# A change to a kernel

A Trainium2 kernel in Tile. Each change is traced through the code before it is run; then its result is given, and at the end why.

## The inputs

From the reference program:

~~~python
D_MODEL = 1024
BATCH = 1
SEQ = 1024
DEPTH = 1
GRID_W = 64
CTX_LEN = 256
D_HYENA = D_MODEL // 2
SHORT_CONV = 3
FILTER_BANDS = 16
FILTER_EMB = 1 + 2 * FILTER_BANDS
FILTER_ORDER = 64
DECAY_TARGET = 1e-2
FAST_DECAY_PCT = 0.3
SLOW_DECAY_PCT = 1.5
HEAD_DIM = 64
D_ATTN = D_MODEL // 2
N_HEADS = D_ATTN // HEAD_DIM
N_KV_HEADS = N_HEADS // 4
GQA_GROUP = N_HEADS // N_KV_HEADS
D_KV = N_KV_HEADS * HEAD_DIM
WINDOW = 128
BLOCK = 128
NB_SIDE = WINDOW // BLOCK
KEYS_PER_BLOCK = (2 * NB_SIDE + 1) * BLOCK
ROPE_BASE = 10000.0
NEG_INF = -1e30
N_BRANCHES = 2
IN_SPLITS = (3 * D_HYENA, 3 * D_HYENA + D_ATTN, 3 * D_HYENA + D_ATTN + D_KV, 3 * D_HYENA + D_ATTN + 2 * D_KV)
IN_COLS = IN_SPLITS[-1] + N_BRANCHES * D_MODEL
N_GROUPS = 4
EXPERTS_PER_GROUP = 4
N_EXPERTS = N_GROUPS * EXPERTS_PER_GROUP
TOP_K = 2
D_EXPERT = D_MODEL // 4
LN_EPS = 1e-5
DEEPNORM_ALPHA = (2.0 * DEPTH) ** 0.25
DEEPNORM_BETA = (8.0 * DEPTH) ** -0.25
~~~

The reference program's inputs, by name, type and shape:

~~~text
x: float32 [1, 1024, 1024]
c: float32 [1, 1024]
ctx: float32 [1, 256, 1024]
c_ctx: float32 [1024]
ada_w: float32 [1, 1024, 6144]
ada_b: float32 [1, 6144]
w_in: float32 [1, 1024, 4352]
hy_conv_w: float32 [1, 3, 1, 1536]
hy_conv_b: float32 [1, 1536]
hy_w1: float32 [1, 33, 64]
hy_b1: float32 [1, 64]
hy_w2: float32 [1, 64, 64]
hy_b2: float32 [1, 64]
hy_w3: float32 [1, 64, 64]
hy_b3: float32 [1, 64]
hy_w4: float32 [1, 64, 1024]
hy_freq: float32 [1, 64]
hy_bias: float32 [1, 512]
attn_sinks: float32 [1, 8]
w_branch_hy: float32 [1, 512, 1024]
w_branch_attn: float32 [1, 512, 1024]
w_out: float32 [1, 1024, 1024]
ln1_g: float32 [1, 1024]
ln1_b: float32 [1, 1024]
w_group: float32 [1, 1024, 4]
b_group: float32 [1, 4]
w_router: float32 [1, 1024, 16]
b_router: float32 [1, 16]
w_gate_e: float32 [1, 16, 1024, 256]
w_up_e: float32 [1, 16, 1024, 256]
w_down_e: float32 [1, 16, 256, 1024]
ln2_g: float32 [1, 1024]
ln2_b: float32 [1, 1024]
~~~

## The kernel

This version passes the check below. Parts that the changes do not touch are left out, as marked.

~~~python
import math
import numpy as np
from contextlib import ExitStack
import concourse.bass as bass
import concourse.tile as tile
from concourse import mybir
F32 = mybir.dt.float32
F32R = mybir.dt.float32r
BF16 = mybir.dt.bfloat16
I32 = mybir.dt.int32
AF = mybir.ActivationFunctionType
OP = mybir.AluOpType
# ... lines 13 to 15 left out
P = 128
D = 1024
L = 1024
NT = 8
# ... lines 20 to 39 left out
PI = math.pi
# ... lines 41 to 54 left out
def _packed(phi):
    t = np.arange(128)
    th = 2 * PI * np.arange(65) / 128 if phi == 0 else (PI + 2 * PI * np.arange(64)) / 128
    C, S = np.cos(np.outer(t, th)), np.sin(np.outer(t, th))
    V, Vs, Ha, Hb = (np.zeros((128, 128)) for _ in range(4))
# ... lines 60 to 70 left out
def _constants():
# ... lines 72 to 76 left out
    for i, phi in enumerate(LEAF_PHI):
        th = (phi + 2 * PI * t) / 128
        ang = np.outer(t, th)
        for s, m in enumerate((np.cos(ang), np.sin(ang), -np.sin(ang))):
# ... lines 81 to 83 left out
        for s, m in enumerate((np.concatenate([gr, gi], 1), np.concatenate([-gi, gr], 1))):
# ... lines 85 to 88 left out
    for i, phi in enumerate((0, PI)):
        V, Vs, Ha, Hb, G = _packed(phi)
        for s, m in enumerate((V, Vs, Ha, Hb)):
            pf[:, i, 0, s], pf[:, i, 1, s] = _hl(m)
        G = G / 16
# ... lines 94 to 135 left out
def _arrays(inp):
# ... lines 137 to 156 left out
    for i, n in enumerate(("hy_w2", "hy_w3")):
# ... lines 158 to 182 left out
def lead(main, fill):
    debt = 0.0
    for want in main:
        debt += want
        while debt > 0:
            c = next(fill, None)
            if c is None:
# ... lines 190 to 193 left out
def both(a, b, na, nb):
    st = [[a, na, 0], [b, nb, 0]]
    while st:
        st.sort(key=lambda s: s[2] / s[1])
        x = next(st[0][0], None)
        if x is None:
# ... lines 200 to 203 left out
def run(g):
    for _ in g:
        pass
class K:
# ... lines 208 to 213 left out
    def mm3(self, ps, whi, wlo, xhi, xlo, first, last):
        mm = self.nc.tensor.matmul
        mm(ps, whi, xhi, start=first, stop=False)
        mm(ps, whi, xlo, start=False, stop=False)
        mm(ps, wlo, xhi, start=False, stop=last)
    def stats(self, pool, src, nm):
# ... lines 220 to 225 left out
        rs = pool.tile([P, 1], F32, name="rs" + nm, tag="rs")
        self.root = nc.scalar.activation(rs, mv[:, 1:2], AF.Sqrt, bias=self.eps)
        nc.vector.reciprocal(rs, rs)
        return mv[:, 0:1], rs
    def stats_act(self, pool, src, nm):
# ... lines 231 to 237 left out
        rs = self.sml.tile([P, 1], F32, name="rs" + nm, tag="rs")
        nc.scalar.activation(rs, s[:, 3:4], AF.Sqrt, bias=self.eps, scale=1.0 / D)
        nc.vector.reciprocal(rs, rs)
        return s[:, 1:2], rs
    def build(self):
        tc, nc, A = self.tc, self.nc, self.A
        with ExitStack() as es:
            cst = es.enter_context(tc.tile_pool(name="cst", bufs=1, reuse_waits="tile"))
            self.dram = es.enter_context(tc.tile_pool(name="dram", bufs=1, space=DRAM, reuse_waits="tile"))
            self.sml = es.enter_context(tc.tile_pool(name="sml", bufs=4, reuse_waits="tile"))
            small = cst.tile([P, 292], F32, name="small")
            nc.scalar.dma_start(small, A["k_small"])
            self.ident = small[:, :128]
# ... lines 251 to 278 left out
            wes, hes = ExitStack(), ExitStack()
            self.wp = wes.enter_context(tc.tile_pool(name="wp", bufs=2, side="right", reuse_waits="tile"))
            wi, wb = A["w_in"], A["w_br"]
            order = [16, 17, 12, 13, 14, 15] + [j + c for c in range(4) for j in (4, 8, 0)] + list(range(18, 34))
            self.w_list = [(wi[j], f"i{j}") for j in order] + [(wb[j], f"b{j}") for j in range(8)]
            self.w_ready, self.pj_bufs = [], None
            hp = hes.enter_context(right("hT"))
            self.hT = [[hp.tile([P, 1024], F32R, name=f"hT{s}{k}") for k in range(KD)] for s in range(2)]
            cps = ExitStack()
            cp = cps.enter_context(right("cT"))
            self.cT = [[cp.tile([P, 2, 256], F32R, name=f"cT{s}{k}") for k in range(4)] for s in range(2)]
            pjs = ExitStack()
            self.pjp = pjs.enter_context(tc.tile_pool(name="pjp", bufs=3, space=PSUM, reuse_waits="tile"))
            kvs = ExitStack()
            self.kvp = kvs.enter_context(tc.tile_pool(name="kvp", bufs=1, reuse_waits="tile"))
            self.phase_start()
            with tc.tile_pool(name="att", bufs=1, reuse_waits="tile") as at:
# ... lines 296 to 303 left out
    def phase_start(self):
        tc, nc, A = self.tc, self.nc, self.A
        with ExitStack() as es:
            sb = es.enter_context(tc.tile_pool(name="st_sb", bufs=2, reuse_waits="tile"))
            ps = es.enter_context(tc.tile_pool(name="st_ps", bufs=2, space=PSUM, reuse_waits="tile"))
# ... lines 309 to 318 left out
            def fetch(i):
                for j in range(2):
                    w = aw[i, j] = sb.tile([P, 8, 256], F32, name=f"aw{i}{j}", tag="aw", bufs=AW)
                    c0 = j * 1024 + i * 256
                    for h in range(2 if (i, j) == (0, 0) else 1):
                        r = slice(h * 512, (h + 1) * 512) if (i, j) == (0, 0) else slice(0, 1024)
# ... lines 325 to 358 left out
            def turned(i):
                pc = self.pjp.tile([P, 2, 2, 2], F32, name="pc", tag="pj", bufs=3)
                for j in range(2):
                    for h in range(2):
                        nc.tensor.transpose(pc[:, j, h], mrow[i][:, j, h * P:(h + 1) * P], self.ident[:2, :2])
                for j in range(2):
                    o = slice(8 * j + 2 * i, 8 * j + 2 * i + 2)
                    nc.vector.tensor_add(ad[:, o], pc[:, j], bias[:, o])
            def block(k, g):
                pt = ps.tile([P, 512], F32, name="pt", tag="pt", bufs=3)
                for i in range(4):
                    nc.tensor.transpose(pt[:, i * P:(i + 1) * P], xn[4 * g + i][:, k * P:(k + 1) * P], self.ident)
                return pt
            def out(k, g, pt):
                gs = slice(g * 512, (g + 1) * 512)
                self.mod_split(sb, pt, ad, k, 0, self.hT[0][k][:, gs], self.hT[1][k][:, gs])
            def context(k):
                pt = ps.tile([P, 512], F32, name="pt", tag="pt", bufs=3)
                for kk in range(2):
                    for i in range(2):
                        o = kk * 256 + i * P
                        nc.tensor.transpose(pt[:, o:o + P], cn[i][:, (2 * k + kk) * P:(2 * k + kk + 1) * P], self.ident)
# ... lines 381 to 460 left out
        nc.scalar.activation(t, pt, AF.Identity, bias=ad[:, k, c:c + 1], scale=ad[:, 8 + k, c:c + 1])
# ... lines 462 to 494 left out
    def load_w(self, src, nm):
# ... lines 496 to 502 left out
        self.w_ready.append((hi, lo))
# ... lines 504 to 514 left out
    def proj(self, pp, cb, ctx=None):
# ... lines 516 to 527 left out
        if ctx is not None:
# ... lines 529 to 534 left out
    def att_tiles(self, at):
        self.kk = [[at.tile([P, 1280], F32R, name=f"kk{s}{v}") for v in range(2)] for s in range(2)]
        self.vst = at.tile([P, 10, 2, P], F32R, name="vst")
        self.qs = [at.tile([P, 1024], F32R, name=f"qs{h}") for h in range(8)]
    def phase_qkv(self, cps):
        tc, nc, A = self.tc, self.nc, self.A
        with ExitStack() as es:
            sb = es.enter_context(tc.tile_pool(name="qk_sb", bufs=1, reuse_waits="tile"))
            pp = es.enter_context(tc.tile_pool(name="qk_ps", bufs=3, space=PSUM, reuse_waits="tile"))
# ... lines 544 to 557 left out
            for v in range(2):
                for o in range(2):
                    src = kb[v * 64:(v + 1) * 64]
                    own, hi, lo = slice(v * 64, v * 64 + 64), self.kk[0][v], self.kk[1][v]
                    dst = own if o == 0 else slice(64 - v * 64, 128 - v * 64)
# ... lines 563 to 566 left out
                          lambda g, ps: nc.scalar.activation(vb[:, g * 512:(g + 1) * 512], ps, AF.Copy),
                          lambda ps: nc.scalar.activation(vb[:, 1024:], ps, AF.Copy)))
            for t0 in range(0, 10, 4):
                n = min(4, 10 - t0)
                pt = pp.tile([P, 4, 2, 64], F32, name="vtp", tag="pt", bufs=2)
                for i in range(n):
                    nc.tensor.transpose(pt[:, i].rearrange("p v c -> p (v c)"), vb[:, (t0 + i) * P:(t0 + i + 1) * P],
                                        self.ident)
                hi, lo = self.vst[:, t0:t0 + n, :, :64], self.vst[:, t0:t0 + n, :, 64:]
                nc.scalar.activation(hi, pt[:, :n], AF.Copy)
                nc.vector.tensor_sub(lo, pt[:, :n], hi.bitcast(F32))
            cps.close()
            def queries():
                for c in range(4):
                    qb = sb.tile([P, 1024], F32, name=f"qb{c}", tag="qb", bufs=2)
                    yield from self.proj(self.pjp, lambda g, ps: nc.scalar.activation(qb[:, g * 512:(g + 1) * 512], ps, AF.Copy))
                    rotate(qb)
                    for v in range(2):
                        own, oth = slice(v * 64, v * 64 + 64), slice(64 - v * 64, 128 - v * 64)
                        q = self.qs[2 * c + v]
                        nc.scalar.activation(q[own], qb[own], AF.Copy, scale=0.125)
                        nc.vector.scalar_tensor_tensor(q[oth], qb[own], 0.125, q[own].bitcast(F32), op0=OP.mult,
                                                       op1=OP.subtract)
            T2 = lambda n: sb.tile([P, 2, 256], F32, name=n, tag="mr", bufs=5)
            weave((queries(), 32), (self.mod_rows(self.pjp, T2, dict(tag="pj", bufs=3), MOD_Q), 1 + 9 * len(MOD_Q)))
    def mod_rows(self, pp, T2, ptag, parts):
        nc, A = self.nc, self.A
        for i in parts:
            acc = T2("ac").rearrange("p a b -> p (a b)")
            c0 = 2048 + i * 512
            nc.gpsimd.memset(acc, 0.0)
            nc.sync.dma_start(acc[0:1], A["ada_b2"][:, i * 512:(i + 1) * 512])
            for k in range(KD):
                w = T2("aw2").rearrange("p a b -> p (a b)")
                nc.sync.dma_start(w, A["ada_w"][k * P:(k + 1) * P, c0:c0 + 512])
                nc.vector.scalar_tensor_tensor(acc, w, self.silc[:, k:k + 1], acc, op0=OP.mult, op1=OP.add)
                yield
            p1 = pp.tile([1, 512], F32, name="p1", **ptag)
            nc.tensor.matmul(p1, self.onec, acc, start=True, stop=True)
            nc.scalar.activation(acc[0:1], p1, AF.Identity, bias=1.0 if i // 2 == 2 else 0.0)
            nc.sync.dma_start(self.d_row[i // 2:i // 2 + 1, i % 2 * 512:i % 2 * 512 + 512], acc[0:1])
            yield
    def conv_all(self, pp, sb):
        nc, A, cols = self.nc, self.A, self.cols
        def conv(j):
            u = sb.tile([P, 1026], F32, name=f"u{j}", tag="u", bufs=1)
            o = sb.tile([P, 1024], F32, name=f"o{j}", tag="o", bufs=3)
            nc.gpsimd.memset(u[:, 0:1], 0.0)
            nc.gpsimd.memset(u[:, 1025:1026], 0.0)
            w = [cols[:, 32 + 12 * i + j:33 + 12 * i + j] for i in range(4)]
            def cb(g, ps):
                nc.scalar.activation(u[:, 1 + g * 512:1 + (g + 1) * 512], ps, AF.Copy)
                nc.scalar.activation(o[:, g * 512:(g + 1) * 512], ps, AF.Identity, bias=w[3], scale=w[1])
            yield from self.proj(pp, cb)
            nc.vector.scalar_tensor_tensor(o, u[:, 0:1024], w[0], o, op0=OP.mult, op1=OP.add)
            nc.vector.scalar_tensor_tensor(o, u[:, 2:1026], w[2], o, op0=OP.mult, op1=OP.add)
            return o
        for c in range(4):
            x1 = yield from conv(4 + c)
            v = yield from conv(8 + c)
            nc.vector.tensor_mul(v, v, x1)
            nc.sync.dma_start(self.d_v[c], v)
            x0 = yield from conv(c)
            nc.sync.dma_start(self.d_x0[c], x0)
    def gates(self, pp, sb, js):
        nc = self.nc
        for j in js:
            def cb(g, ps, j=j):
                o = sb.tile([P, 512], F32, name="go", tag="go", bufs=1)
                nc.scalar.activation(o, ps, AF.Sigmoid)
                nc.sync.dma_start(self.d_gate[j][:, g * 512:(g + 1) * 512], o)
            yield from self.proj(pp, cb)
    def phase_att(self):
        tc, nc, A = self.tc, self.nc, self.A
        with ExitStack() as es:
            sb = es.enter_context(tc.tile_pool(name="at_sb", bufs=2, reuse_waits="tile"))
            pp = es.enter_context(tc.tile_pool(name="at_ps", bufs=2, space=PSUM, reuse_waits="tile"))
            mk = sb.tile([P, 1920], BF16, name="mk", bufs=1)
            nc.gpsimd.dma_start(mk, A["k_mask"])
            def fill():
                yield from self.conv_all(pp, sb)
            weave((self.attend(pp, sb, mk), 66), (fill(), 96))
    def attend(self, pp, sb, mk):
        nc = self.nc
        st = {}
        def scores(i):
            c, n = divmod(i, 8)
            k0 = max(n - 1, 0) * P
            W = min(n + 2, 8) * P - k0
            kv = c // 2
            sp = pp.tile([P, 1536], F32, name="sp", tag="sp", bufs=1)
            for a in range(2):
                win = sp[:, 512 - W:512] if a == 0 else sp[:, 1024:1024 + W]
                ctx = sp[:, 512:768] if a == 0 else sp[:, 768:1024]
                q = self.qs[2 * c + a][:, n * P:(n + 1) * P]
                for dst, src in ((win, slice(k0, k0 + W)), (ctx, slice(1024, 1280))):
                    for s in range(2):
                        nc.tensor.matmul(dst, q, self.kk[s][kv][:, src], start=(s == 0), stop=(s == 1))
            p = sb.tile([P, 2, 640], F32, name="p", tag="p", bufs=3)
            m = sb.tile([P, 8], F32, name="m", tag="m", bufs=4)
            T = W + 256
            h0 = 2 * c
            for a in range(2):
                src = sp[:, 512 - W:768] if a == 0 else sp[:, 768:1024 + W]
                if a == 0:
                    o = 384 if n == 0 else 896 if n == 7 else 256
                else:
                    o = 1408 if n == 0 else 0
                nc.vector.tensor_tensor_reduce(p[:, a, :T], src, mk[:, o:o + T], 1.0, self.sink[:, h0 + a:h0 + a + 1],
                                               OP.add, OP.max, m[:, a:a + 1])
            nc.vector.tensor_scalar(m[:, 2:4], m[:, 0:2], -1.0, None, op0=OP.mult)
            nc.vector.tensor_sub(m[:, 4:6], self.sink[:, h0:h0 + 2], m[:, 0:2])
            for a in range(2):
                nc.scalar.activation(p[:, a, :T], p[:, a, :T], AF.Exp, bias=m[:, 2 + a:3 + a], accum_out=m[:, 6 + a:7 + a])
            nc.scalar.activation(m[:, 4:6], m[:, 4:6], AF.Exp)
            nc.vector.tensor_add(m[:, 6:8], m[:, 6:8], m[:, 4:6])
            nc.vector.reciprocal(m[:, 6:8], m[:, 6:8])
            for a in range(2):
                nc.vector.tensor_scalar(p[:, a, :T], p[:, a, :T], m[:, 6 + a:7 + a], None, op0=OP.mult)
            st[i] = (p, k0, W)
        def values(i):
            c, n = divmod(i, 8)
            kv = c // 2
            p, k0, W = st.pop(i)
            nw = W // P
            ch = [(j * P, 256 + j * P, k0 // P + j) for j in range(nw)] + [(W + j * P, j * P, 8 + j) for j in range(2)]
            po = pp.tile([P, 256], F32, name="po", tag="po", bufs=1)
            first = True
            for j0 in range(0, len(ch), 2):
                g = ch[j0:j0 + 2]
                pt = pp.tile([P, 512], F32, name="pt", tag="pt", bufs=2)
                for i2, cc in enumerate(g):
                    for a in range(2):
                        o = i2 * 256 + a * P
                        nc.tensor.transpose(pt[:, o:o + P], p[:, a, cc[a]:cc[a] + P], self.ident)
                N = 256 * len(g)
                th = sb.tile([P, 512], F32R, name="th", tag="th", bufs=3)
                tl = sb.tile([P, 512], F32R, name="tl", tag="tl", bufs=3)
                nc.scalar.activation(th[:, :N], pt[:, :N], AF.Copy)
                nc.vector.tensor_sub(tl[:, :N], pt[:, :N], th[:, :N].bitcast(F32))
                for i2, cc in enumerate(g):
                    for x in (th, tl):
                        last = j0 + i2 == len(ch) - 1 and x is tl
                        nc.tensor.matmul(po, self.vst[:, cc[2], kv], x[:, i2 * 256:(i2 + 1) * 256], start=first, stop=last)
                        first = False
            y = sb.tile([P, P], F32, name="y", tag="y", bufs=2)
            t = sb.tile([64, 256], F32, name="yt", tag="yt", bufs=2)
            nc.scalar.activation(t, po[64:128], AF.Copy)
            for a in range(2):
                nc.vector.tensor_add(y[a * 64:(a + 1) * 64], po[:64, a * P:(a + 1) * P], t[:, a * P:(a + 1) * P])
            nc.sync.dma_start(self.d_at[c][:, n * P:(n + 1) * P], y)
        for i in range(33):
            if i < 32:
                scores(i)
            yield
            if i > 0:
                values(i - 1)
            yield
    def phase_hyena(self, hes, wes, right):
        tc, nc = self.tc, self.nc
        self.pj_bufs = 2
        with ExitStack() as es:
            sb = es.enter_context(tc.tile_pool(name="hy_sb", bufs=2, reuse_waits="tile"))
            pp = es.enter_context(tc.tile_pool(name="hy_ps", bufs=2, space=PSUM, reuse_waits="tile"))
            T2 = lambda n: sb.tile([P, 2, 256], F32, name=n, tag="P2", bufs=6)
            mod = self.mod_rows(pp, T2, dict(tag="fw", bufs=4), MOD_H)
            def main():
                n = 0
                for want in self.hyena(pp, sb):
                    n += 9 * len(MOD_H) / 80
                    while n >= 1:
                        next(mod, None)
                        n -= 1
                    yield want * FILL
                run(mod)
            def fill():
                yield from self.gates(pp, sb, range(16))
                hes.close()
                yh = wes.enter_context(right("yh"))
                self.yh = [[yh.tile([P, 1024], F32R, name=f"yh{s}{k}") for k in range(4)] for s in range(2)]
                with right("ya") as ya:
                    yield from self.at_branch(pp, sb, ya)
            self.yh, self.spilled = None, []
            lead(main(), fill())
    def at_branch(self, pp, sb, pool):
        nc = self.nc
        ya = [[pool.tile([P, 1024], F32R, name=f"ya{s}{k}") for k in range(4)] for s in range(2)]
        for k in range(4):
            r = sb.tile([P, 1024], F32, name="yr", **(dict(tag="P4", bufs=6) if k else dict(tag="hd", bufs=1)))
            nc.sync.dma_start(r, self.d_at[k])
            self.split(ya[0][k], ya[1][k], r)
        for j in range(8):
            if j % 2 == 0:
                w = self.weights()
            for h in range(2):
                hs = slice(h * 512, (h + 1) * 512)
                gt = sb.tile([P, 512], F32, name="gt", tag="P2", bufs=6)
                nc.sync.dma_start(gt, self.d_gate[8 + j][:, hs])
                ps = pp.tile([P, 512], F32, name="pb", tag="pj", bufs=2)
                for k in range(4):
                    kk = 4 * (j % 2) + k
                    self.mm3(ps, w[0][:, kk], w[1][:, kk], ya[0][k][:, hs], ya[1][k][:, hs], k == 0, k == 3)
                    if k == 1:
                        yield 1.28
                nc.vector.tensor_mul(gt, ps, gt)
                nc.sync.dma_start(self.d_gate[8 + j][:, hs], gt)
                if j % 2 and h == 0:
                    self.ahead()
                yield 1.28
    def hyena(self, pp, sb):
        nc, A = self.nc, self.A
        T8 = lambda n: sb.tile([P, 8, 256], F32, name=n, tag="P8", bufs=5)
        T4 = lambda n: sb.tile([P, 4, 256], F32, name=n, tag="P4", bufs=6)
        T2 = lambda n: sb.tile([P, 2, 256], F32, name=n, tag="P2", bufs=6)
        T1 = lambda n: sb.tile([P, 256], F32, name=n, tag="P1", bufs=2)
        R2 = lambda n: sb.tile([P, 2, 256], F32R, name=n, tag="R2", bufs=8)
        bank = lambda n: pp.tile([P, 2, 256], F32, name=n, tag="fw", bufs=4)
        S = math.sqrt(0.5)
        add, sub, mul, copy = nc.vector.tensor_add, nc.vector.tensor_sub, nc.vector.tensor_mul, nc.scalar.activation
        stt = nc.vector.scalar_tensor_tensor
        def pair(z, n):
            h, l = R2(n + "h"), R2(n + "l")
            self.split(h, l, z)
            return h, l
        def tree_c(T, keep):
            A, ab, cn = T4("A"), T4("ab"), T2("cn")
            b = T4("B") if keep else T[:, :4]
            add(A, T[:, :4], T[:, 4:])
# ... lines 795 to 798 left out
            stt(b[:, 1::2], m, -S, b[:, 0::2], op0=OP.mult, op1=OP.add)
            stt(b[:, 0::2], m, S, b[:, 0::2], op0=OP.mult, op1=OP.add)
# ... lines 801 to 805 left out
        def tree_n1(T):
# ... lines 807 to 809 left out
            for s in range(2):
                lo, hi, d = T[:, 4 * s:4 * s + 2], T[:, 4 * s + 2:4 * s + 4], de[:, 2 * s:2 * s + 2]
                stt(hi, d, -S, lo, op0=OP.mult, op1=OP.add)
                stt(lo, d, S, lo, op0=OP.mult, op1=OP.add)
        def tree_n2(T, s):
# ... lines 815 to 819 left out
            stt(m, hi, math.cos(w), a, op0=OP.mult, op1=OP.add)
# ... lines 821 to 823 left out
        def dft(F, z):
            h, l = z
            ps = bank("dft")
            for o, terms in ((0, ((0, 0), (2, 1))), (1, ((1, 0), (0, 1)))):
                for i, (f, r) in enumerate(terms):
# ... lines 829 to 834 left out
        def load_g(i):
            G = sb.tile([P, 2, 2, 256], F32R, name=f"G{i}", tag="G", bufs=2)
# ... lines 837 to 850 left out
        def inv(i, Y):
            G = load_g(i)
            h, l = Y
            ps = pp.tile([P, 2, 256], F32, name="inv", tag="iv", bufs=2)
            for c in range(2):
                cs = slice(c * P, (c + 1) * P)
# ... lines 857 to 859 left out
        def combine(pl, mi, w):
# ... lines 861 to 869 left out
            stt(n2[:, 1], m, math.cos(w), e, op0=OP.mult, op1=OP.add)
# ... lines 871 to 902 left out
        def signal(f, st):
# ... lines 904 to 907 left out
            for t in range(0, 8, 2):
                ps = bank("vt")
                for i in range(2):
                    for c in range(2):
                        o = (t + i) * P
                        nc.tensor.transpose(ps[:, i, c * P:(c + 1) * P],
                                            vp[c].rearrange("p a b -> p (a b)")[:, o:o + P], self.ident)
                copy(V[:, t:t + 2], ps, AF.Copy)
            yield 1.0
        def cyclic(st):
# ... lines 918 to 958 left out
            for c in range(2):
                cs = slice(c * P, (c + 1) * P)
# ... lines 961 to 974 left out
        def negacyclic(st):
# ... lines 976 to 996 left out
            N.append(combine(a, b, PI / 8))
# ... lines 998 to 1002 left out
            N.append(combine(a, b, 5 * PI / 8))
            yield 2.0
        def finish(f, st):
# ... lines 1006 to 1015 left out
            for R in range(2):
                o = y[:, :, R * 512:R * 512 + 256].rearrange("p c (h t) -> p c h t", h=2)
                add(o, cy[:, 4 * R:4 * R + 2].rearrange("p c (h t) -> p c h t", h=2), pr(lo[:, :, :, R]))
                stt(y[:, :, R * 512 + 256:R * 512 + 512], ff[:, 2 * R:2 * R + 2], S, cy[:, 4 * R + 2:4 * R + 4],
                    op0=OP.mult, op1=OP.add)
            yield 6.0
            for c in range(2):
# ... lines 1023 to 1028 left out
                stt(y[:, c], y[:, c], self.nrm[:, g:g + 1], v, op0=OP.mult, op1=OP.add)
                mul(y[:, c], y[:, c], x0)
                if self.yh is None:
                    nc.sync.dma_start(self.d_hy[g], y[:, c])
                    self.spilled.append(g)
# ... lines 1034 to 1045 left out
    def phase_merge(self, wes):
        tc, nc, A = self.tc, self.nc, self.A
        mes = ExitStack()
        if True:
            mp = mes.enter_context(tc.tile_pool(name="mg", bufs=1, reuse_waits="tile"))
            mg = [[mp.tile([P, 1024], F32R, name=f"mg{s}{k}") for k in range(8)] for s in range(2)]
            wo = [[mp.tile([P, 1024], F32R, name=f"wo{s}{k}") for k in range(8)] for s in range(2)]
            with ExitStack() as es:
                sb = es.enter_context(tc.tile_pool(name="m_sb", bufs=2, reuse_waits="tile"))
                pp = es.enter_context(tc.tile_pool(name="m_ps", bufs=2, space=PSUM, reuse_waits="tile"))
# ... lines 1056 to 1059 left out
                for j in range(8):
                    if j % 2 == 0:
                        w = self.weights()
                    for h in range(2):
                        hs = slice(h * 512, (h + 1) * 512)
# ... lines 1065 to 1085 left out
    def phase_out(self, mg, wo, mes):
        tc, nc, A = self.tc, self.nc, self.A
        stt = nc.vector.scalar_tensor_tensor
        sml = self.sml
        self.cnt = sml.tile([P, 16], F32, name="cnt", bufs=1)
        with ExitStack() as es:
            rp = self.rp = es.enter_context(tc.tile_pool(name="rt", bufs=1, side="right", reuse_waits="tile"))
# ... lines 1093 to 1095 left out
            wo_p = es.enter_context(tc.tile_pool(name="wo", bufs=1, side="right", reuse_waits="tile"))
            sb = es.enter_context(tc.tile_pool(name="o_sb", bufs=2, side="right", reuse_waits="tile"))
            pp = es.enter_context(tc.tile_pool(name="o_ps", bufs=2, space=PSUM, reuse_waits="tile"))
# ... lines 1099 to 1101 left out
            lg_ = self.brow(wo_p, A["rows"][0], "l1g")
            lb_ = self.brow(wo_p, A["rows"][1], "l1b")
# ... lines 1104 to 1126 left out
            self.first = [sml.tile([P, 2, n], F32, name=f"first{n}", bufs=1) for n in (2, 3)]
            nc.vector.memset(self.first[0], float(PAD_ID) / 2)
            nc.vector.memset(self.first[1], 0.0)
# ... lines 1130 to 1132 left out
            def tokens(t):
# ... lines 1134 to 1136 left out
                for h in range(2):
                    hs = slice(h * 512, (h + 1) * 512)
                    ps = pp.tile([P, 512], F32, name="po", tag="po", bufs=3)
                    for k in range(8):
                        ts = slice(t * P, (t + 1) * P)
                        self.mm3(ps, mg[0][k][:, ts], mg[1][k][:, ts], wo[0][k][:, hs], wo[1][k][:, hs], k == 0, k == 7)
                    nc.vector.tensor_mul(r[:, hs], ps, g1[:, hs])
                stt(r, x, ALPHA, r, op0=OP.mult, op1=OP.add)
                mu, rs = self.stats(sml, r, f"a{t}")
                x1 = sb.tile([P, 1024], F32, name="x1", tag="x1")
                stt(x1, r, mu, lg_, op0=OP.subtract, op1=OP.mult)
                stt(x1, x1, rs, lb_, op0=OP.mult, op1=OP.add)
                mu, rs = self.stats(sml, x1, f"b{t}") if t == NT - 1 else self.stats_act(sb, x1, f"b{t}")
                h2 = sb.tile([P, 1024], F32, name="h2", tag="h2")
                stt(h2, x1, mu, sc2, op0=OP.subtract, op1=OP.mult)
                i = stt(h2, h2, rs, sh2, op0=OP.mult, op1=OP.add)
                nc.sync.dma_start(self.d_h2[t * P:(t + 1) * P], h2)
                return x1, h2, (i, self.root)
            def scores(t, x1, h2, _):
                ht = sb.tile([P, 8, P], F32, name="ht", tag="ht", bufs=1)
                for q in range(2):
                    pt = pp.tile([P, 4, P], F32, name="pt", tag="pt", bufs=2)
                    for i in range(4):
                        nc.tensor.transpose(pt[:, i], h2[:, (4 * q + i) * P:(4 * q + i + 1) * P], self.ident)
# ... lines 1161 to 1164 left out
                for x, o in ((lg[0], slice(0, 4)), (lg[1], slice(4, 20))):
# ... lines 1166 to 1172 left out
            for t in range(NT):
                cur = tokens(t)
                if t > 0:
                    with ExitStack() as order:
                        if t == NT - 1:
                            for i in cur[2][:1]:
                                order.enter_context(tc.issue_after(i.ins))
                        scores(t - 1, *prev)
                prev = cur
            scores(NT - 1, *prev)
            pc = pp.tile([P, 16], F32, name="pc", tag="pr", bufs=2)
            for t in range(NT):
                nc.tensor.matmul(pc, self.ones, self.E[:, t], start=(t == 0), stop=(t == NT - 1))
            nc.vector.tensor_copy(self.cnt, pc)
            self.order(pp)
            mes.close()
            self.open_moe(pp)
    def open_moe(self, pp):
        tc, nc, A = self.tc, self.nc, self.A
        es = self.moe_es = ExitStack()
        self.wes2 = ExitStack()
        kp = self.kp = es.enter_context(tc.tile_pool(name="g2", bufs=1, reuse_waits="tile"))
# ... lines 1195 to 1197 left out
        self.e_w = self.wes2.enter_context(tc.tile_pool(name="e_w", bufs=2, reuse_waits="tile"))
# ... lines 1199 to 1201 left out
        pg = [pp.tile([P, 512], F32, name=f"g2{h}", tag="po", bufs=3) for h in range(2)]
# ... lines 1203 to 1207 left out
        for h in range(2):
            hs = slice(h * 512, (h + 1) * 512)
            nc.vector.tensor_add(g2[:, hs], pg[h], g2[:, hs])
    def route(self, pp, lg, t0, t1):
        nc, sml = self.nc, self.sml
        G = t1 - t0
        tt, red = nc.vector.tensor_tensor, nc.vector.tensor_reduce
        cnt = [0]
        def new(shape, dt=F32):
            cnt[0] += 1
            return self.rp.tile([P] + shape, dt, name=f"r{t0}_{cnt[0]}", tag=f"r{cnt[0]}", bufs=1)
# ... lines 1219 to 1257 left out
        def first(i, src, out):
            f = self.first[i]
# ... lines 1260 to 1264 left out
            if t1 == NT:
                with nc.allow_low_precision(reason="whole numbers"):
                    red(out, f, AX, OP.add)
        first(0, self.tokm[:, t0:t1], self.idi0)
        for k, o in enumerate((o1, o2)):
# ... lines 1270 to 1294 left out
        first(1, w3, self.wt0)
        rs, q, posi = new([G, 16]), new([2, G, 16]), new([2, G, 1], I32)
        tt(rs, rk, self.base[:, None, :].to_broadcast([P, G, 16]), op=OP.add)
        for k in range(2):
            tt(q[:, k], E[:, k], rs, op=OP.mult)
        with nc.allow_low_precision(reason="whole numbers"):
            red(posi, q, AX, OP.add)
        for t in range(G):
            for k in range(2):
# ... lines 1304 to 1306 left out
                for other in self.scat:
                    self.tc.declare_no_dep(i.ins, other.ins, reason="other rows")
                self.scat.append(i)
        if t1 < NT:
# ... lines 1311 to 1315 left out
    def order(self, pp):
        nc, sml, k = self.nc, self.sml, self.ranks
        pk = pp.tile([16, 1], F32, name="pk", tag="pr", bufs=2)
        for t in range(NT):
            nc.tensor.matmul(pk, self.E[:, t], self.ones[:, 0:1], start=(t == 0), stop=(t == NT - 1))
# ... lines 1321 to 1368 left out
    def rest(self, g2):
        tc, nc, A = self.tc, self.nc, self.A
        ds = bass.ds
        with ExitStack() as es:
            seen = set()
            for i in reversed(list(nc.cur_bb.bb.instructions)):
                if i.engine not in seen:
                    seen.add(i.engine)
                    es.enter_context(tc.issue_after(i))
            n = nc.values_load(self.nov[0:1, 0:1], min_val=0, max_val=16)
        with ExitStack() as es:
            sb = es.enter_context(tc.tile_pool(name="v_sb", bufs=1))
            pp = es.enter_context(tc.tile_pool(name="v_ps", bufs=1, space=PSUM))
            with tc.For_i(0, n) as i:
# ... lines 1383 to 1396 left out
                for k in range(8):
                    nc.tensor.transpose(pt[:, k], x[:, k * P:(k + 1) * P], self.ident)
# ... lines 1399 to 1411 left out
                for h in range(2):
                    hs = slice(h * 512, (h + 1) * 512)
# ... lines 1414 to 1418 left out
    def phase_moe(self):
        tc, nc, A = self.tc, self.nc, self.A
        kp, g2, ew = self.kp, self.g2, self.e_w
        fp = self.moe_es.enter_context(tc.tile_pool(name="ln2", bufs=1, side="right", reuse_waits="tile"))
        self.ln2 = [fp.tile([P, 1024], F32, name=f"ln2{i}") for i in range(2)]
        with self.wes2, ExitStack() as es:
            sb = es.enter_context(tc.tile_pool(name="e_sb", bufs=2, reuse_waits="tile"))
            pp = es.enter_context(tc.tile_pool(name="e_ps", bufs=2, space=PSUM, reuse_waits="tile"))
            ids = sb.tile([16, 2 * P, 2], F32, name="ids", bufs=1)
            def after(i, others, why):
                for other in others:
                    tc.add_manual_dep(i.ins, other.ins.name,
# ... lines 1431 to 1435 left out
                pi = [pp.tile([P, 2, 16], F32, name=f"pi{o}", tag="pt", bufs=3) for o in range(2)]
# ... lines 1437 to 1444 left out
            def load(e, part=range(3)):
                W.setdefault(e, [])
                r0 = 0
                if e > 0:
                    with tc.issue_after(i_ids.ins):
                        r0 = nc.sync.value_load(self.slot_e[0:1, e:e + 1], min_val=0, max_val=(NE - 1) * P)
                rows = bass.ds(r0, P) if e > 0 else slice(0, P)
                for q in part:
                    rt = ew.tile([P, 2048], F32, name=f"er{q}", tag="er", bufs=3)
                    i = nc.sync.dma_start(rt, A["w_gu"][rows, q * 2048:(q + 1) * 2048] if q < 2 else A["w_dn"][rows, :])
                    if e == 1:
                        after(i, gathers, "the first tokens come first")
                    for h in range(2):
# ... lines 1458 to 1460 left out
                        W[e].append((hi, lo))
# ... lines 1462 to 1466 left out
            def gather(e, s):
                x = (ew.tile([P, 1024], F32, name="xe", tag="el", bufs=12) if e == 0 else
                     sb.tile([P, 1024], F32, name="xg", tag="xg", bufs=3))
                gathers.append(nc.gpsimd.indirect_dma_start(
# ... lines 1471 to 1473 left out
            def turn(x):
                h, l = (sb.tile([P, 8, P], F32R, name=n, tag=n, bufs=3) for n in ("xh", "xl"))
                for k in range(2):
                    pt = pp.tile([P, 4, P], F32, name="pt", tag="pt", bufs=3)
                    for i in range(4):
                        self.turned = nc.tensor.transpose(pt[:, i], x[:, (4 * k + i) * P:(4 * k + i + 1) * P], self.ident)
                    self.done = self.split(h[:, 4 * k:4 * k + 4], l[:, 4 * k:4 * k + 4], pt)
                return h, l
# ... lines 1482 to 1486 left out
                sg = sb.tile([P, 256], F32, name="sg", tag="sg", bufs=2)
                nc.scalar.activation(sg, pg[:, 0], AF.Silu)
                nc.vector.scalar_tensor_tensor(sg, pg[:, 1], place(e, s)[1], sg, op0=OP.mult, op1=OP.mult)
                return sg
            def down(e, s, sg):
                ph = pp.tile([P, 2, P], F32, name="ph", tag="ph", bufs=1)
                for f in range(2):
                    nc.tensor.transpose(ph[:, f], sg[:, f * P:(f + 1) * P], self.ident)
                hh, hl = (sb.tile([P, 2, P], F32R, name=n, tag=n, bufs=2) for n in ("hh", "hl"))
                self.split(hh, hl, ph)
                y = sb.tile([P, 1024], F32, name="y", tag="y", bufs=3)
                for h in range(2):
                    hs = slice(h * 512, (h + 1) * 512)
                    ps = pp.tile([P, 512], F32, name="py", tag="py", bufs=2)
                    for f in range(2):
                        self.mm3(ps, hh[:, f], hl[:, f], W[e][4 + f][0][:, hs], W[e][4 + f][1][:, hs], f == 0, f == 1)
                    nc.vector.tensor_mul(y[:, hs], ps, g2[:, hs])
                self.add_rows(y, place(e, s)[0])
            slots = [0] + [x for j in range(1, NTWO) for x in (j, j + NTWO - 1) if x < NE]
            tiles = [(e, s) for e in slots for s in range(2 if e < NTWO else 1)]
            load(0, range(2))
            idi = wt = i_ids = None
            x = {i: gather(*tiles[i]) for i in range(2)}
            for i in self.scat[-LATE:]:
                for g in gathers:
                    tc.add_manual_dep(i.ins, g.ins.name,
                                      mybir.DependencyInfo(mybir.DependencyClass.NoSync, mybir.DependencyReason.DATA),
                                      reason="the first tokens come first")
            for i in range(-3, len(tiles)):
                if i == -1:
                    with tc.issue_after(self.turned.ins):
                        i_ids, idi, wt = tokens()
                if i + 3 < len(tiles):
                    e, s = tiles[i + 3]
                    if s == 0 and e > 0:
                        load(e)
                    if i + 3 not in x:
                        x[i + 3] = gather(e, s)
                if i == LN2AT:
                    for j in range(2):
                        nc.sync.dma_start(self.ln2[j], A["rows"][2 + j].partition_broadcast(P))
                if i == 0:
                    with tc.issue_after(gathers[1].ins):
                        self.plan_rest(kp, pp)
                if 0 <= i + 2 < len(tiles):
                    x[i + 2] = turn(x[i + 2])
                if i + 2 == 0:
                    with tc.issue_after(self.turned.ins):
                        self.slots(pp)
                    with tc.issue_after(self.done[0].ins), tc.issue_after(self.done[1].ins):
                        load(0, (2,))
                if 0 <= i + 1 < len(tiles):
                    x[i + 1] = hidden(*tiles[i + 1], x[i + 1])
                if i >= 0:
                    down(*tiles[i], x.pop(i))
        self.rest(g2)
        self.final()
        self.moe_es.close()
    def final(self):
        tc, nc, A = self.tc, self.nc, self.A
        stt = nc.vector.scalar_tensor_tensor
        with ExitStack() as es:
            sb = es.enter_context(tc.tile_pool(name="f_sb", bufs=2, reuse_waits="tile"))
            lg_, lb_ = self.ln2
            add, root = sb.tile([P, NT, 6], F32, name="fs", bufs=1), sb.tile([P, 1], F32, name="warm", bufs=1)
            nc.scalar.activation(root, self.eps, AF.Sqrt)
            r = []
            for t in range(NT):
                r.append(sb.tile([P, 1024], F32, name="r", bufs=8))
                nc.sync.dma_start(r[t], self.d_r[t * P:(t + 1) * P])
            def mean(t):
                junk = sb.tile([P, 1024], F32, name="jm", tag="jk", bufs=2)
                nc.scalar.activation(junk, r[t], AF.Copy, scale=-1.0 / D, accum_out=add[:, t, 0:1])
            def rest(t):
                s = add[:, t]
                junk = sb.tile([P, 1024], F32, name="jv", tag="jk", bufs=2)
                nc.scalar.activation(junk, r[t], AF.Square, bias=s[:, 0:1], accum_out=s[:, 1:2])
                nc.scalar.activation(s[:, 2:3], s[:, 1:2], AF.Sqrt, bias=self.eps, scale=1.0 / D)
                finish(t, s[:, 0:1], s[:, 2:3])
            def finish(t, nmu, sd):
                rs = add[:, t, 3:4]
                nc.vector.reciprocal(rs, sd)
                o = sb.tile([P, 1024], F32, name="o", bufs=4)
                stt(o, r[t], nmu, lg_, op0=OP.add, op1=OP.mult)
                stt(o, o, rs, lb_, op0=OP.mult, op1=OP.add)
                nc.sync.dma_start(self.out[t * P:(t + 1) * P], o)
            def first(t):
                st = sb.tile([P, 2, 6], F32, name="st", bufs=1)
                for h in range(2):
                    nc.vector.bn_stats(st[:, h], r[t][:, h * 512:(h + 1) * 512])
                mv = sb.tile([P, 2], F32, name="mv", bufs=1)
                nc.vector.bn_aggr(mv, st)
                nc.scalar.activation(add[:, t, 2:3], mv[:, 1:2], AF.Sqrt, bias=self.eps)
                nc.vector.tensor_scalar(add[:, t, 0:1], mv[:, 0:1], -1.0, None, op0=OP.mult)
                finish(t, add[:, t, 0:1], add[:, t, 2:3])
            first(0)
            mean(1)
            for t in range(1, NT):
                if t + 1 < NT:
                    mean(t + 1)
                rest(t)
def kernel(**inputs):
    import concourse.bacc as bacc
    from concourse.bass_utils import run_bass_kernel_spmd
    arrays = {**_arrays(inputs), **_constants()}
    nc = bacc.Bacc("TRN2", target_bir_lowering=False, num_devices=1)
    A = {n: nc.dram_tensor(n, a.shape, mybir.dt.from_np(a.dtype), kind="ExternalInput").ap() for n, a in arrays.items()}
    out = nc.dram_tensor("out", (L, D), F32, kind="ExternalOutput").ap()
    with tile.TileContext(nc) as tc:
        K(tc, A, out).build()
    r = run_bass_kernel_spmd(nc, [arrays], core_ids=[0])
    return r.results[0]["out"].reshape(1, L, D)
~~~

## The check

Each version is built for the chip and then run in the instruction-level simulator with its race detector on. The run must end, and the outputs must be finite and agree with the reference within bounds. A version can fail by a data race, a semaphore race, a deadlock, NaN or inf, wrong values, a read of memory that it has not written, or a refusal by the build. The simulator fills memory that was never written with NaN and refuses most reads of bytes that still belong to an earlier tile. Tile gives a tile its slot at its first write; tiles of one tag take their slots in the order in which the code first writes them, while other ready work may be reordered; a deadlock over slots is found when the kernel is built.

## Change 1, to the kernel above

~~~diff
--- before.py
+++ after.py
@@ -647,7 +647,7 @@
                 yield from self.conv_all(pp, sb)
             weave((self.attend(pp, sb, mk), 66), (fill(), 96))
     def attend(self, pp, sb, mk):
-        nc = self.nc
+        nc, tc = self.nc, self.tc
         st = {}
         def scores(i):
             c, n = divmod(i, 8)
@@ -691,24 +691,35 @@
             nw = W // P
             ch = [(j * P, 256 + j * P, k0 // P + j) for j in range(nw)] + [(W + j * P, j * P, 8 + j) for j in range(2)]
             po = pp.tile([P, 256], F32, name="po", tag="po", bufs=1)
-            first = True
-            for j0 in range(0, len(ch), 2):
+            parts = []
+            def turn(j0):
                 g = ch[j0:j0 + 2]
                 pt = pp.tile([P, 512], F32, name="pt", tag="pt", bufs=2)
                 for i2, cc in enumerate(g):
                     for a in range(2):
                         o = i2 * 256 + a * P
-                        nc.tensor.transpose(pt[:, o:o + P], p[:, a, cc[a]:cc[a] + P], self.ident)
+                        last = nc.tensor.transpose(pt[:, o:o + P], p[:, a, cc[a]:cc[a] + P], self.ident)
                 N = 256 * len(g)
                 th = sb.tile([P, 512], F32R, name="th", tag="th", bufs=3)
                 tl = sb.tile([P, 512], F32R, name="tl", tag="tl", bufs=3)
                 nc.scalar.activation(th[:, :N], pt[:, :N], AF.Copy)
                 nc.vector.tensor_sub(tl[:, :N], pt[:, :N], th[:, :N].bitcast(F32))
-                for i2, cc in enumerate(g):
+                parts.append((j0, g, th, tl, last))
+            def add(k):
+                j0, g, th, tl, _ = parts[k]
+                with ExitStack() as order:
+                    if len(parts) > k + 1:
+                        order.enter_context(tc.issue_after(parts[k + 1][4].ins))
                     for x in (th, tl):
-                        last = j0 + i2 == len(ch) - 1 and x is tl
-                        nc.tensor.matmul(po, self.vst[:, cc[2], kv], x[:, i2 * 256:(i2 + 1) * 256], start=first, stop=last)
-                        first = False
+                        for i2, cc in enumerate(g):
+                            nc.tensor.matmul(po, self.vst[:, cc[2], kv], x[:, i2 * 256:(i2 + 1) * 256],
+                                             start=(j0 + i2 == 0 and x is th), stop=(j0 + i2 == len(ch) - 1 and x is tl))
+            n = (len(ch) + 1) // 2
+            for k in range(n):
+                turn(2 * k)
+                if k > 0:
+                    add(k - 1)
+            add(n - 1)
             y = sb.tile([P, P], F32, name="y", tag="y", bufs=2)
             t = sb.tile([64, 256], F32, name="yt", tag="yt", bufs=2)
             nc.scalar.activation(t, po[64:128], AF.Copy)
~~~

### Trace

1. The hunks in order.
   - `attend` now binds `tc` beside `nc`.
   - In `values`, `first` and the single loop over `j0` go. A list `parts` and a nested `turn(j0)` come in; `turn` writes `pt` (PSUM, tag "pt", 2 buffers), `th` and `tl` (SBUF, 3 buffers each), and keeps the last transpose.
   - A nested `add(k)` issues the matmuls into `po` (PSUM, 1 buffer), under `tc.issue_after` when a later part exists. Its loop order is all `th`, then all `tl`, with new `start` and `stop` formulas.
   - A driver loop starts with `n = (len(ch) + 1) // 2`, calls `turn(2 * k)` and then `add(k - 1)`, and ends with `add(n - 1)`.
   - The tail that writes `t` and `y` and stores to `d_at` is unchanged.

2. Names: do `tc`, `ExitStack` and `parts` exist where they are used? `self.tc` is used throughout the class, `ExitStack` is imported at the top, and `parts` is set before both closures are called. `kv`, `p`, `po` and `ch` are locals of `values`. The inner `last` belongs to `turn` alone. These names resolve.

3. Trip counts. `W = min(n + 2, 8) * P - k0`.
   - Block 0: `k0` = 0, `W` = 256, `nw` = 2, `len(ch)` = 4, so two parts.
   - Block 3: `k0` = 256, `W` = 640 - 256 = 384, `nw` = 3, `len(ch)` = 5, so three parts, the last holding one chunk.
   - Block 7: `k0` = 768, `W` = 256, so again two parts.

4. Does accumulation into `po` still start and stop once? For block 3, `add(0)` issues th0 with `start=True`, because `j0 + i2 == 0 and x is th`. Then come th1, tl0 and tl1 without start, since tl0 fails `x is th`. `add(1)` covers chunks 2 and 3. `add(2)` has chunk 4: th4, then tl4 with `stop=True` at index 4. The total is ten matmuls, one start first and one stop last. With four chunks the stop falls on tl3, the last matmul of `add(1)`. The Trainium skill's PSUM page says a first matmul clears the written bits of its whole bank over its quadrants, and the rest add. All write the same 256 columns of `po`, so the sum is the same products in another order.

5. Could a transpose between two matmuls into `po` disturb those bits? The interleaved transposes write `pt`, a tile of its own. The skill's PSUM page confines the clearing to the bank written, and two live tiles do not share a bank: `pt` is 2 KiB and `po` is padded to one bank. The open accumulation stays intact.

6. Can the new order edges form a cycle with the slots? `add(k)` waits for the last transpose of part k+1. That transpose needs `p`, which is complete, and a `pt` slot held before by part k-1. Part k-1 frees `pt` after its `activation` and `tensor_sub`, neither of which depends on `add(k)`. With three parts, `turn(2)` writes a third `th`; the slot it takes belonged to a part of the previous `values` call, whose matmuls are all earlier in the code. At most two parts have unread `th` and `tl` at once, against three buffers. The edge joins two TensorE instructions and points from an earlier one in code to a later one. No cycle appears.

7. Operand legality: the matmul still takes `self.vst[:, cc[2], kv]` and an F32R slice of 256 columns, and the transposes are as before. For the one-chunk part, `N` = 256, and only columns 0 to 255 of `th` and `tl` are written and read. No unwritten columns are touched here.

8. The tail reads names set above it. Which value does `n` have at the store? `values` opens with `c, n = divmod(i, 8)`, so `n` is the query block. The new driver rebinds the same local: `n = (len(ch) + 1) // 2`. The unchanged store follows: `nc.sync.dma_start(self.d_at[c][:, n * P:(n + 1) * P], y)`. No line restores `n`.

9. By hand for c = 0.
   - i = 0: `n` becomes 2, so the store goes to columns 256 to 383 instead of 0 to 127.
   - i = 1 to 6: `n` becomes 3, so six stores land on columns 384 to 511.
   - i = 7: `n` becomes 2, so columns 256 to 383 are overwritten.
   - c = 1, 2 and 3 repeat this.

   Columns 0 to 255 and 512 to 1023 of every `d_at[c]` receive no store from `attend`. The repeated stores to the same columns are write-after-write on a tracked tile, which Tile orders, so no race follows.

10. Who reads those columns? `at_branch` loads the whole row: `nc.sync.dma_start(r, self.d_at[k])` into a [128, 1024] tile, then `self.split(ya[0][k], ya[1][k], r)`. The matmuls use `ya[..][k][:, hs]` for both halves, and the result multiplies `gt` and is stored into `d_gate[8 + j]`, which feeds the merge. The creation of `d_at` is among the lines left out; the printed lines show no other writer. The `dram` pool has one buffer, and no printed earlier tile would own those bytes. The simulator's fill for never-written memory is NaN, so three quarters of the attention output is NaN where this load reads it. The 256 written columns would also hold the wrong blocks.

11. Weighing: the reordering, the accumulation flags and the order edges hold. The shadowed `n` is certain on every schedule. It causes a read of never-written DRAM columns, which should show as NaN in the attention branch before any comparison of values. A refusal of that read as unwritten memory is the near alternative; wrong finite values come behind both. The forecast is failure by NaN.

Verdict before the run: it produces NaN or inf (chance of passing: 2 in 100).

### Result

The version produced NaN or inf.

~~~text
NonfiniteError: d_at0_102 has 98304 nan elements, 75%
~~~

## Trying a fix

Steps 8 and 9 of the trace found this fault: the driver's `n = (len(ch) + 1) // 2` replaces the query block. Stores then reach only columns 256 to 511 of `d_at0_102`, and the 768 unwritten columns times 128 rows are the 98304 nan elements, 75%. The part count needs its own name.

~~~diff
--- before.py
+++ after.py
@@ -715,10 +715,10 @@
                             nc.tensor.matmul(po, self.vst[:, cc[2], kv], x[:, i2 * 256:(i2 + 1) * 256],
                                              start=(j0 + i2 == 0 and x is th), stop=(j0 + i2 == len(ch) - 1 and x is tl))
-            n = (len(ch) + 1) // 2
-            for k in range(n):
+            np_ = (len(ch) + 1) // 2
+            for k in range(np_):
                 turn(2 * k)
                 if k > 0:
                     add(k - 1)
-            add(n - 1)
+            add(np_ - 1)
             y = sb.tile([P, P], F32, name="y", tag="y", bufs=2)
             t = sb.tile([64, 256], F32, name="yt", tag="yt", bufs=2)
~~~

With the part count in `np_`, the store reads the query block again, so each `d_at[c]` receives eight disjoint blocks of 128 columns. The name collides with nothing printed. What remains is the reordering: ten or eight matmuls with one start and one stop, three `th` buffers against two unread parts, and order edges between TensorE instructions that point forward in the code. A deadlock or an order problem there is the remaining risk, and it looks small. Chance of passing: 91 in 100.

The patched version passed the check.

The run confirms that renaming the part count to `np_` removes the fault, and that the reordered matmuls and order edges pass in the simulator; the patched version was not run on a chip. The patch cures the fault, adds no order and gives up nothing of the change. The forecast's order edges and buffer counts were checked only together, in this one run. No other printed place in `values` needs mending.

## Why change 1 failed

The rule is Python scoping, from the code: a name assigned anywhere in `values` is one local for the whole call, so the tail reads its latest value. Before the change nothing between the `divmod` line and the store assigned `n`; the old loop used `j0`, `i2`, `a` and `N`. The NaN fill is the simulator's. A chip would be harmed too (not run): it would read whatever the unwritten DRAM columns held, and columns 256 to 511 would carry the wrong blocks.

The trace in hindsight. Steps 8 and 9 decided it: the store's `n` was traced back to the new assignment, and the eight trips for c = 0 were run to show which columns are reached. Their counts and column ranges hold.

Step 10 said openly that the creation of `d_at` is left out. The result of change 1 settles that doubt, since no left-out line filled the other columns before the read, and it settles NaN over a refusal of the read. The findings of steps 4 to 6 on accumulation and order edges agree with the patched version, which keeps those lines and passed, but one passing run does not prove each of them alone.

To carry over. When a loop body is reshaped into helper closures plus a driver loop, check every new local against names the unchanged tail still reads, and evaluate the store's index for a first and a middle trip.
